# A change to a kernel

A Trainium2 kernel in Tile. Each change is traced through the code before it is run; then its result is given, and at the end why.

## The inputs

From the reference program:

~~~python
D_MODEL = 1024
BATCH = 1
SEQ = 512
DEPTH = 2
GRID_W = 64
CTX_LEN = 256
HEAD_DIM = 64
BRANCH_W = 256
N_BRANCH = 4
A_Q_HEADS = 4
A_KV_HEADS = 2
D_Q_HEADS = 4
D_KV_HEADS = 2
FNET_GROUPS = 4
SGU_GROUPS = 4
GROUP_W = 64
CHUNK = 128
Q_BLOCK = 128
WINDOW = 128
ROPE_BASE = 10000.0
EPS = 1e-6
KV_W = 128
IN_SIZES = (BRANCH_W, KV_W, KV_W, BRANCH_W,
            BRANCH_W, KV_W, KV_W, BRANCH_W,
            BRANCH_W, BRANCH_W,
            BRANCH_W, BRANCH_W, BRANCH_W)
IN_W = 9 * BRANCH_W + 4 * KV_W
CHUNK_2 = 64
ROPE_THETA = 10000.0
NORM_EPS = 1e-6
F32 = jnp.float32
SSM_HEAD_DIM = 64
SSM_HEADS = D_MODEL // SSM_HEAD_DIM
SSM_INNER = SSM_HEADS * SSM_HEAD_DIM
SSM_STATE = 128
SSM_GROUPS = 2
CONV_WIDTH = 4
SSM_CONV_CH = SSM_INNER + 2 * SSM_GROUPS * SSM_STATE
DIFF_HEAD_DIM = 64
DIFF_HEADS = D_MODEL // (2 * DIFF_HEAD_DIM)
DIFF_WIDTH = DIFF_HEADS * 2 * DIFF_HEAD_DIM
EVEN_SIZES = (SSM_INNER, SSM_CONV_CH, SSM_HEADS, DIFF_WIDTH, DIFF_WIDTH, DIFF_WIDTH)
def setup_inputs(seed=0):
    out = dict(first_inputs(seed))
    for name, value in second_inputs(seed + 1).items():
        if name != "x":
            out[name + "_2"] = value
    return out
def setup_inputs(seed=0):
    import zlib
    import numpy as np
    out = dict(_drawn_inputs(seed))
    spreads = {}
    factors = {'ctx': 3.239,
     'norm_w': 6.703,
     'qn_a': 8.0,
     'kn_a': 8.0,
     'qn_d': 8.0,
     'kn_d': 8.0,
     'sink_d': 8.0,
     'b_sp': 8.0,
     'b_merge': 8.0,
     'norm_mix_2': 20.873,
     'ev_conv_b_2': 58.688,
     'ev_d_skip_2': 200.0,
     'ev_gate_norm_2': 64.0,
     'ev_subln_2': 64.0,
     'od_lam_re_2': 64.0,
     'od_lam_im_2': 37.272,
     'od_log_step_2': 42.32,
     'od_b_re_2': 54.544,
     'od_b_im_2': 54.12,
     'od_c_re_2': 53.008,
     'od_c_im_2': 54.224,
     'od_d_skip_2': 64.0,
     'od_b_glu_2': 200.0,
     'od_q_norm_2': 200.0,
     'od_kv_norm_2': 200.0,
     'norm_ffn_2': 34.674,
     'norm_final_2': 186.497,
     'ev_lambdas_2': 3.704}
    for name, (base, spread) in spreads.items():
        noise = np.random.default_rng([zlib.crc32(name.encode()), seed]).standard_normal(out[name].shape)
        drawn = base * np.exp(spread * noise) if base else spread * noise
        out[name] = jnp.asarray(drawn.astype(out[name].dtype))
    for name, factor in factors.items():
        out[name] = (out[name] * factor).astype(out[name].dtype)
    return out
~~~

## The kernel

This version passes the check below. Parts that the changes do not touch are left out, as marked.

~~~python
import itertools
import math
from contextlib import ExitStack, nullcontext
import numpy as np
import concourse.bass as bass
import concourse.tile as tile
from concourse import mybir
F32 = mybir.dt.float32
F32R = mybir.dt.float32r
BF16 = mybir.dt.bfloat16
I32 = mybir.dt.int32
AF = mybir.ActivationFunctionType
ALU = mybir.AluOpType
AX = mybir.AxisListType
PSUM = bass.MemoryType.PSUM
P = 128
# ... lines 17 to 82 left out
class Kern:
    def __init__(self, ctx, tc, I, out, dbg=None):
        self.tc, self.I, self.out, self.dbg = tc, I, out, dbg or {}
        nc = self.nc = tc.nc
        self.V, self.S, self.G, self.T = nc.vector, nc.scalar, nc.gpsimd, nc.tensor
        self.uid = 0
        self.nb, self.hbm, self.ad = {}, {}, {}
# ... lines 90 to 94 left out
        self.wp = pool("wp", 2)
        self.sm = pool("sm", 3)
        self.mm = pool("mm", 2, space=PSUM)
        self.tp = pool("tp", 2, space=PSUM)
        self.banks, self.turn = [(self.mm, "mm")] * 2, 0
        self.urgent = False
    def tl(self, pool, shape, dt=F32, tag="t", bufs=None):
        self.uid += 1
        kw = {} if bufs is None else {"bufs": bufs}
        return pool.tile(list(shape), dt, name=f"{tag}_{self.uid}", tag=tag, **kw)
    def mt(self):
        self.turn += 1
        pool, tag = self.banks[self.turn % len(self.banks)]
        return self.tl(pool, [P, 512], F32, tag)
# ... lines 109 to 113 left out
    def pool(self, st, name, bufs=1, **k):
# ... lines 115 to 122 left out
    def setup(self):
        nc, I = self.nc, self.I
# ... lines 125 to 140 left out
        self.l0p = self.pool(self.st0, "l0", side="right")
# ... lines 142 to 146 left out
        self.toks = [self.load_tok(self.l0p, 0)]
        self.vec_cols(0)
    def setup1(self):
        nc, I = self.nc, self.I
# ... lines 151 to 157 left out
    def setup_cols(self):
# ... lines 159 to 162 left out
        self.G.tensor_copy(mb[:, 0, :], self.ident)
        self.G.tensor_copy(mb[:, 1:3, :], self.mk)
# ... lines 165 to 180 left out
        ps = self.tl(self.tp, [P, 512], F32, "tp")
# ... lines 182 to 186 left out
    def wload(self, src, kt, n, pool=None, tag="w"):
        if pool is None:
            raw, hi, lo = (self.tl(self.wp, [P, kt, n], t, "w" + m) for t, m in ((F32, "raw"), (F32R, "hi"), (F32R, "lo")))
        else:
            raw = self.tl(pool, [P, kt, n], F32, tag + "raw", bufs=1)
            hi, lo = (self.tl(pool, [P, kt, n], F32R, tag + m, bufs=2) for m in ("hi", "lo"))
        if not isinstance(src, list):
            self.nc.sync.dma_start(raw, src)
        else:
            for i, s in enumerate(src):
                self.nc.sync.dma_start(raw[:, :, i * n // len(src):(i + 1) * n // len(src)], s)
        h = (kt + 1) // 2
        with self.tc.high_priority() if self.urgent else nullcontext():
            for a, b, e in ((0, h, self.V), (h, kt, self.G)):
                self.S.copy(hi[:, a:b], raw[:, a:b])
                e.tensor_tensor(lo[:, a:b], raw[:, a:b], hi[:, a:b].bitcast(F32), ALU.subtract)
        return hi, lo
    def mm3(self, ps, lh, ll, rh, rl, first, last):
        self.T.matmul(ps, lh, rh, start=first, stop=False)
        self.T.matmul(ps, lh, rl, start=False, stop=False)
        self.T.matmul(ps, ll, rh, start=False, stop=last)
    def fm(self, ps, w, c0, act, n, m=P, first=True, last=True):
        kt = len(act)
        for k in range(kt):
            self.mm3(ps, w[0][:, k, c0:c0 + m], w[1][:, k, c0:c0 + m], act[k][0][:, :n], act[k][1][:, :n],
                     first and k == 0, last and k == kt - 1)
    def tm(self, ps, w, c0, n, act, t0, m=P, first=True, last=True):
        kt = len(act)
        for k in range(kt):
            self.mm3(ps, act[k][0][:, t0:t0 + m], act[k][1][:, t0:t0 + m], w[0][:, k, c0:c0 + n],
                     w[1][:, k, c0:c0 + n], first and k == 0, last and k == kt - 1)
    def split(self, hi, lo, src, n=None, eng=None):
        self.S.copy(hi, src)
        (eng or self.V).tensor_tensor(lo, src, hi.bitcast(F32), ALU.subtract)
    def rsq(self, src, scale, eps, shape, tag="rsq"):
        V = self.V
# ... lines 223 to 225 left out
        V.tensor_scalar(x, src, scale, eps, ALU.mult, ALU.add)
# ... lines 227 to 229 left out
        for _ in range(3):
# ... lines 231 to 236 left out
        ps = self.tl(self.tp, [P, 512], F32, "tp")
# ... lines 238 to 240 left out
    def add_sq(self, pool, ssq, src, k, tag="sq", bufs=2):
        if k == 0:
            self.S.activation(ssq, src, AF.Square)
            return
        sq = self.tl(pool, [P, src.shape[-1]], F32, tag, bufs=bufs)
        self.S.activation(sq, src, AF.Square)
        (self.V if k == 7 else self.G).tensor_tensor(ssq, ssq, sq, ALU.add)
    def bcast(self, r, nt):
        ps = self.tl(self.tp, [P, 512], F32, "tp")
# ... lines 250 to 253 left out
    def norm_fm(self, tp, xs, n, ssq, w, bias, hi_tag, lo_tag, pool):
# ... lines 255 to 259 left out
        for k in range(8):
# ... lines 261 to 266 left out
            act.append((hi, lo))
            yield
        return act
    def norm_begin(self, w):
        self.nw, self.act = w, []
        self.ssq = self.tl(self.np, [P, 512], F32, "ssq")
    def norm_feed(self, x, pool, tag="sq", bufs=2):
        k = len(self.act)
        hi, lo = self.tl(self.hp, [P, 512], F32R, "hhi"), self.tl(self.hp, [P, 512], F32R, "hlo")
        self.S.activation(hi, x, AF.Copy, scale=self.nw[:, k:k + 1])
        self.V.scalar_tensor_tensor(lo, x, self.nw[:, k:k + 1], hi.bitcast(F32), ALU.mult, ALU.subtract)
        self.act.append((hi, lo))
        self.add_sq(pool, self.ssq, x, k, tag, bufs)
    def norm_units(self):
        pend = []
        n = 0
        while True:
            f = yield
            n += 1
            if f is not None:
                pend.append(f)
# ... lines 288 to 292 left out
            while pend and (f is None or len(pend) > 1):
                pend.pop(0)()
    def silu_c(self):
# ... lines 296 to 299 left out
        self.sT = self.tl(self.cp, [P, 8, 32], F32, "sT")
        self.V.memset(self.sT, 0.0)
        for i in range(2):
            self.V.tensor_scalar(self.sT[:, :, i], t[:, 8 * i:8 * i + 8], 0.5, None, ALU.mult)
    def ada_alloc(self, l):
        ad = self.ad[l] = self.tl(self.cp, [P, 2, 24], F32, f"ada{l}")
        self.nb[l] = {i: (ad[:, i, 8:16], ad[:, i, 0:8], ad[:, i, 16:24]) for i in range(2)}
        hb = self.hbm[l] = self.tl(self.cp, [P, 32], F32, f"hbm{l}")
        self.V.tensor_scalar(hb, self.col("b_merge", l), 0.5, None, ALU.mult)
    def ada(self, l, parts):
        w = self.I["w_ada"][l]
        bad = self.col("b_ada", l)
        ad = self.ad[l]
        ms = [m for m in range(12) if m // 8 in parts]
        def load(m):
            part, k = divmod(m, 8)
            if part == 0:
                src = w[k * P:(k + 1) * P, 0:2048].rearrange("p (a n) -> p a n", a=2)
            else:
                src = w[2 * k * P:2 * (k + 1) * P, 2048:3072].rearrange("(a p) n -> p a n", p=P)
            raw = self.tl(self.wp, [P, 2, 1024], F32, "wraw")
            self.nc.sync.dma_start(raw, src)
            return raw
        ahead = 1
        raws = [load(m) for m in ms[:ahead]]
        ps = None
        for x, m in enumerate(ms):
            if x + ahead < len(ms):
                raws.append(load(ms[x + ahead]))
            raw = raws.pop(0)
            part, k = divmod(m, 8)
            if k == 0:
                ps = self.mt()
            for a in range(2):
                for j in range(2):
                    g, row, n = (2 * a + j, k, 8) if part == 0 else (2 * a + j, 2 * k + a, 4)
                    self.T.matmul(ps[32 * g:32 * g + 32, :], self.sT[:, row, :], raw[:, a, j * 512:(j + 1) * 512],
                                  start=(k == 0), stop=(k == n - 1))
            if m in (7, 11):
                sb = self.tl(self.wp, [P, 512], F32, "wraw")
                self.V.tensor_copy(sb, ps)
                pt = self.tl(self.tp, [P, 512], F32, "tp")
                for b in range(4):
                    self.T.transpose(pt[:, b * P:b * P + P], sb[:, b * P:(b + 1) * P], self.ident)
                ptv = pt.rearrange("p (b r) -> p b r", b=4)
                for i in range(2):
                    for g in range(4):
                        o = 4 * g if part == 0 else 16 + g % 2 * 4
                        dst = ad[:, i, o:o + 4]
                        add = dst if part and g > 1 else bad[:, o:o + 4]
                        self.V.tensor_tensor(dst, ptv[:, :, 32 * g + i], add, ALU.add)
            if m == 7:
                nw = self.col("norm_w", l)
                for i in range(2):
                    self.V.scalar_tensor_tensor(ad[:, i, 8:16], ad[:, i, 8:16], 1.0, nw, ALU.add, ALU.mult)
            yield
    def load_tok(self, pool, which):
        src, nt = (self.I["x"][0], 4) if which == 0 else (self.I["ctx"][0], 2)
        t = self.tl(pool, [P, nt, 1024], F32, f"xtok{which}")
        for a in range(nt):
            self.nc.sync.dma_start(t[:, a], src[a * P:(a + 1) * P])
        return t, nt
    def layer0_norm(self, i, hcp):
        xt, nt = self.toks[i]
        ss = self.tl(self.sm, [P, nt], F32, "l0ss")
        sq = self.tl(self.hp, [P, 1024], BF16, "hhi")
        for t in range(nt):
            self.S.activation(sq, xt[:, t, :], AF.Square, accum_out=ss[:, t:t + 1])
        r = self.rsq(ss, 1.0 / 1024, EPS, [P, nt], "nrm")
        for t in range(nt):
            self.V.tensor_scalar(xt[:, t, :], xt[:, t, :], r[:, t:t + 1], None, ALU.mult)
        n = nt * P
        xn = [self.tl(*((self.xp, [P, 512], F32, "x"), (hcp, [P, 256], F32, "xc"))[i]) for _ in range(8)]
        yield xn, n
        for k in range(8):
            ps = self.tl(self.tp, [P, 512], F32, "tp")
# ... lines 376 to 414 stand in the diff
            self.T.transpose(pt[:, b * P:b * P + P], sb[:, b * P:(b + 1) * P], self.ident)
# ... lines 416 to 479 stand in the diff
                (self.S.copy if br else self.V.tensor_copy)(kvt[br][:, tt, :], pss[tt][:, 256 * br:256 * br + 256])
        return acts, ap, [(t[:, :, 0:128], t[:, :, 128:256]) for t in kvt]
    def block1(self):
        for l in range(2):
            self.layer(l, self.bst, self.hcp)
    def win(self, l, c0, n=256):
        return self.wload(self.I["w_in"][l][:, c0:c0 + n].rearrange("(k p) n -> p k n", p=P), 8, n)
    def layer(self, l, bst, hcp):
        nc, V, S, G, T, I = self.nc, self.V, self.S, self.G, self.T, self.I
        full = l == 0
        ls = ExitStack()
        if not full:
            yp = self.pool(ls, "y1", 8)
        asx = ExitStack()
        ex = ExitStack()
        self.lend(ex)
# ... lines 496 to 502 stand in the diff
            self.setup_cols()
            self.setup2_load()
            self.vst.close()
            self.st0.close()
        else:
            nb = self.nb[1]
            acts, qp, kvs = self.proj_kv(l, asx, self.gc, self.norm_fm(
                self.l1p, self.x, 512, self.ssqs[0], nb[0][0], nb[0][1], "hhi", "hlo", self.hp))
            self.l1st.close()
            bst.close()
            self.np = self.pool(self.ctx, "np", side="right")
        NS = [512, 256]
        streams = (0, 1) if full else (0,)
        if full:
            yx = [self.tl(self.xp, [P, 512], F32, "x") for _ in range(8)]
            yc = [self.tl(hcp, [P, 256], F32, "xc") for _ in range(8)]
        else:
            yx = [self.tl(yp, [P, 512], F32, "y1") for _ in range(8)]
            yc = None
        Y = lambda r, j: [(yx[r * 2 + j], 0)] + ([(yc[r * 2 + j], 1)] if full else [])
        s1 = ExitStack()
        p1 = self.pool(s1, "p1")
        wsp = self.tl(p1, [P, 4, P], F32, "wsp")
        nc.gpsimd.dma_start(wsp, I["w_sp"][l].rearrange("g p q -> p g q"))
        bsp = self.tl(p1, [1, 512], F32, "bsp")
        nc.gpsimd.dma_start(bsp, I["b_sp"][l].rearrange("g p -> (g p)").unsqueeze(0))
        ps = self.tl(self.tp, [P, 512], F32, "tp")
        for g in range(4):
            T.transpose(ps[:, g * P:(g + 1) * P], wsp[:, g, :], self.ident)
        wspT = self.tl(p1, [P, 512], F32, "wspT")
        S.copy(wspT, ps)
        hds = [self.run(self.proj_heads(l, 0, acts, full, qp, kvs[0])), None]
        def second():
            hds[1] = yield from self.proj_heads(l, 1, acts, full, qp, kvs[1])
        side = second()
        def beside(n):
            for _ in range(n):
                next(side, None)
        beside(6 if full else 4)
        self.urgent = True
        wcv = self.win(l, 2304)
        nt1 = 6 if full else 4
        v = self.tl(p1, [P, nt1, 256], F32, "sguv")
        for tt in range(nt1):
            i = 0 if tt < 4 else 1
            ps = self.mt()
            self.tm(ps[:, :256], wcv, 0, 256, acts[i], tt * P if i == 0 else (tt - 4) * P)
# ... lines 550 to 553 left out
        for j in range(2):
            for i in streams:
                ps = self.mt()
                self.fm(ps[:, :NS[i]], wcu, j * P, acts[i], NS[i])
                S.activation(u[i][j], ps[:, :NS[i]], AF.Gelu)
                beside(2)
        for j in range(2):
            for i in streams:
                ps = self.mt()
# ... lines 563 to 583 left out
        for j in range(2):
            for i in streams:
                ps = self.mt()
                self.fm(ps[:, :NS[i]], wbf, j * P, acts[i], NS[i])
                S.copy(fT[i][j], ps[:, :NS[i]])
                beside(4)
        for _ in side:
            pass
        side = self.heads_T(0, 0, hds, tr, full, tkp)
        ps = self.tl(self.tp, [P, 512], F32, "tp")
# ... lines 594 to 597 left out
        G.memset(bd, 0.0)
# ... lines 599 to 602 left out
        pss, g1s = {}, {}
# ... lines 604 to 615 left out
        def tokens(m):
# ... lines 617 to 619 left out
            if t == 0:
                pss[i] = [[self.mt() for _ in range(2)] for _ in range(2)]
            g1, fc = g1s.pop(m)
            for j in range(2):
                for s in range(2):
                    T.matmul(pss[i][j][s][:, :nh], g1[:, j, s * P:(s + 1) * P], fc[:, s, :], start=(t == 0), stop=(t == nt - 1))
            if t < nt - 1:
                return
            for j in range(2):
                y = Y(2, j)[i][0]
                fe = self.tl(p1, [P, 257], F32, "fe")
                S.copy(fe[:, :nh], pss[i][j][0][:, :nh])
                V.tensor_tensor(y[:, :nh], fe[:, :nh], pss[i][j][1][:, :nh], ALU.add)
                V.tensor_tensor(y[:, nh:], fe[:, nh - 2:0:-1], pss[i][j][1][:, nh - 2:0:-1], ALU.subtract)
# ... lines 634 to 639 left out
        at = self.pool(s2, "at", 2, space=PSUM)
        ni = 12 if full else 8
        def gates(rs, pool, tag, bufs, steps):
            for r, c0 in rs:
                w = self.win(l, c0)
                for j in range(2):
                    for i in reversed(streams):
                        n = NS[i]
                        ps = self.mt()
                        for k in range(8):
                            self.mm3(ps[:, :n], w[0][:, k, j * P:(j + 1) * P], w[1][:, k, j * P:(j + 1) * P], *acts[i][k],
# ... lines 651 to 657 left out
                        G.tensor_tensor(y, y, t, ALU.mult)
                        yield
        early, late = ((3, 2560), (2, 1792)), ((0, 512), (1, 1280))
        if full:
            self.ada_alloc(1)
            others = self.every(itertools.chain(self.ada(0, (1,)), self.ada(1, (0, 1))), 2)
# ... lines 664 to 666 left out
        for _ in side:
            pass
# ... lines 669 to 671 left out
        for f in fills:
            for _ in f[3]:
                pass
# ... lines 675 to 685 left out
        def splits():
            for r in (3, 2, 0, 1):
                for j in range(2):
                    for i in reversed(streams):
                        hi = self.tl(mp, [P, NS[i]], F32R, f"yhi{i}")
                        lo = self.tl(mp, [P, NS[i]], F32R, f"ylo{i}")
                        self.split(hi, lo, Y(r, j)[i][0], eng=G)
# ... lines 693 to 695 left out
        for _ in gates(late, mp, "mt{}", 2, False):
            next(side, None)
            for _ in range(1 if full else 2):
                next(sp)
        for _ in side:
            pass
# ... lines 702 to 704 left out
        def merged(i, d):
            hi = self.tl(mp, [P, NS[i]], F32R, f"yhi{i}")
            lo = self.tl(mp, [P, NS[i]], F32R, f"ylo{i}")
            src = (yx, yc)[i][d]
            S.activation(hi, src, AF.Copy, scale=0.25)
            V.scalar_tensor_tensor(lo, src, 0.25, hi.bitcast(F32), ALU.mult, ALU.subtract)
            mact[i][d] = hi, lo
        wm, wb = I["w_merge"][l], I["w_br"][l].rearrange("r w d -> (r w) d")
        for dp in range(4):
            for r in (3, 2, 0, 1):
                wbc = self.wload(wb[r * 256:(r + 1) * 256, dp * 256:dp * 256 + 256].rearrange("(k p) n -> p k n", p=P),
                                 2, 256, wbp, "wb")
                wmc = self.wload(wm[:, r * 1024 + dp * 256:r * 1024 + dp * 256 + 256]
                                 .rearrange("(k p) n -> p k n", p=P), 8, 256)
                for dd, i in [(dd, i) for dd in range(2) for i in reversed(streams)]:
                    next(side, None)
                    d = dp * 2 + dd
                    n = NS[i]
                    pgt = self.mt()
                    self.fm(pgt[:, :n], wmc, dd * P, acts[i], n)
                    py = self.mt()
                    for k in range(2):
                        hi, lo = yhl[i, 2 * r + k]
                        self.mm3(py[:, :n], wbc[0][:, k, dd * P:(dd + 1) * P], wbc[1][:, k, dd * P:(dd + 1) * P],
                                 hi, lo, k == 0, k == 1)
                    t = self.tl(mp, [P, n], F32, f"mt{i}", bufs=2)
# ... lines 731 to 734 left out
                    else:
                        V.scalar_tensor_tensor(t, t, 1.0, py[:, :n], ALU.add, ALU.mult)
                        (V if r == 1 and dp == 3 else G).tensor_tensor(acc, acc, t, ALU.add)
# ... lines 738 to 743 left out
        for _ in side:
            pass
# ... lines 746 to 755 left out
        for dp in range(4):
            w = self.wload(I["w_out"][l][:, dp * 256:dp * 256 + 256].rearrange("(k p) n -> p k n", p=P), 8, 256)
            for i in reversed(streams):
# ... lines 759 to 763 left out
                for dd in range(2):
                    d = dp * 2 + dd
                    ps = self.mt()
                    ahead = full and d == 7 and i == 0
                    for k in range(8):
                        self.mm3(ps[:, :n], w[0][:, k, dd * P:(dd + 1) * P], w[1][:, k, dd * P:(dd + 1) * P], *mact[i][k], k == 0, k == 7)
                        if ahead and k == 4:
                            next(self.gc)
                    if ahead:
                        next(self.gc)
                        next(self.gc)
# ... lines 775 to 784 left out
                    if full:
                        self.add_sq(mp, self.ssqs[i], xn, d, f"mt{i}")
                    else:
                        self.norm_feed(xn, mp, "mt0")
                    if full and d == 6 and i == 0:
                        nb = self.nb[1][1]
                        self.gc = self.norm_fm(self.l1p, new[1], 256, self.ssqs[1], nb[0], nb[1], "chi", "clo", hcp)
                        next(self.gc)
# ... lines 793 to 799 left out
    def proj_kv(self, l, st, gc, gx):
# ... lines 801 to 805 left out
        w.append(self.win(l, 1024))
        for br in range(2):
            for tt in (4, 5):
                ps = self.mt()
                self.tm(ps[:, :256], w[br], 0, 256, hc, (tt - 4) * P)
                S.copy(kvt[br][:, tt, :], ps[:, :256])
                if br or tt == 5:
                    next(gx)
        hx = self.run(gx)
        for br in range(2):
            pss = [self.mt() for _ in range(4)]
            if br == 0:
                for k in range(8):
                    for tt in range(4):
                        hi, lo = (t[:, tt * P:(tt + 1) * P] for t in hx[k])
                        self.mm3(pss[tt][:, :256], hi, lo, w[br][0][:, k, :], w[br][1][:, k, :], k == 0, k == 7)
            for tt in range(4):
                if br:
                    self.tm(pss[tt][:, :256], w[br], 0, 256, hx, tt * P)
                S.copy(kvt[br][:, tt, :], pss[tt][:, :256])
        return [hx, hc], ap, [(t[:, :, 0:128], t[:, :, 128:256]) for t in kvt]
    def proj_heads(self, l, br, acts, full, ap, kv):
        nc, V, S, G, T, I = self.nc, self.V, self.S, self.G, self.T, self.I
# ... lines 829 to 832 left out
        wqk = self.tl(ap, [P, 2, 64], F32, "wqk")
# ... lines 834 to 837 left out
        for tt in range(ntt if full else 4):
            ps = self.mt()
            if tt < 4:
                self.tm(ps[:, :256], w, 0, 256, acts[0], tt * P)
            else:
                self.tm(ps[:, :256], w, 0, 256, acts[1], (tt - 4) * P)
            S.copy(q[:, tt, :], ps[:, :256])
            yield
        for half, src, nh, tts in ((0, q, 4, ntt if full else 4), (1, k, 2, ntt)):
            tab = self.tl(ap, [P, 2, 4, 64], F32, "tab")
            wh = wqk[:, half, :]
            G.tensor_tensor(tab[:, 0], rc, wh.unsqueeze(1).to_broadcast([P, 4, 64]), ALU.mult)
            w5 = wh.rearrange("p (a u d) -> p a u d", a=2, u=2)
            o5, r5 = (x.rearrange("p t (a u d) -> p t a u d", a=2, u=2) for x in (tab[:, 1], rs))
            for a in range(2):
                for u in range(2):
                    G.tensor_tensor(o5[:, :, a, u, :], r5[:, :, a, u, :],
# ... lines 855 to 857 left out
            for tt in range(tts):
                sq = self.tl(ap, [P, 256], F32, "hsq")
                S.activation(sq[:, :w], src[:, tt, :], AF.Square)
                V.tensor_reduce(ss[:, tt * nh:(tt + 1) * nh], sq[:, :w].rearrange("p (h d) -> p h d", d=64), AX.X, ALU.add)
                x = src[:, tt, :].rearrange("p (h d) -> p h d", d=64)
                if tt >= 4:
                    G.tensor_tensor(x, x, wh.unsqueeze(1).to_broadcast([P, nh, 64]), ALU.mult)
                else:
# ... lines 866 to 868 left out
                    for u in range(2):
                        G.tensor_tensor(t5[:, :, :, u, :], x5[:, :, :, 1 - u, :],
# ... lines 871 to 877 left out
            for tt in range(tts):
                x = src[:, tt, :].rearrange("p (h d) -> p h d", d=64)
# ... lines 880 to 883 left out
    def heads_T(self, br, kv, hds, tr, full, ap):
        V, S, T = self.V, self.S, self.T
        q, k, _ = hds[br]
        kk = self.tl(ap, [P, 2, 768], F32R, "tk", bufs=2)
        for t0, t1_ in ((0, 4), (4, 6)):
# ... lines 889 to 893 left out
            self.split(a[0:64, 0], a[0:64, 1], ps[0:64, :n])
# ... lines 895 to 897 left out
        for h in (2 * kv, 2 * kv + 1):
# ... lines 899 to 908 left out
            tq.append(t)
        tr[br, kv] = tq, kk[:, 0], kk[:, 1]
    def attn1(self, l, hds, tr, Y, full, ap, at, fills):
        nc, V, S, G, T = self.nc, self.V, self.S, self.G, self.T
# ... lines 913 to 915 left out
        def scores(m):
            br, i, pair, qi, j = items[m]
            for f in fills:
                first, last, rate, gen, done = f
# ... lines 920 to 923 left out
                elif m >= first:
                    for _ in range(rate):
                        next(gen, None)
            tq, kh, kl = tr[br, pair]
            if i == 1:
                segs, c0 = [(512, 512, 256, ())], 512
            elif br == 0:
                segs, c0 = [(0, 0, 512, ()), (512, 512, 256, ())], 0
            else:
                b0, b1 = max(qi - 1, 0), min(qi + 2, 4)
                nl = (b1 - b0) * P
                c0 = 512 - nl
                mk = []
                if b0 < qi:
                    mk.append((c0, self.mb_prev))
                if b1 > qi + 1:
                    mk.append((512 - P, self.mb_next))
                segs = [(c0, b0 * P, nl, mk), (512, 512, 256, ())]
# ... lines 942 to 945 left out
            for pc, kc, w, mk in segs:
                T.matmul(sc[:, pc:pc + w], tq[j][:, q0:q0 + P], kh[:, kc:kc + w], start=True, stop=False)
                T.matmul(sc[:, pc:pc + w], tq[j][:, q0:q0 + P], kl[:, kc:kc + w], start=False, stop=not mk)
                for x, (mc, mask) in enumerate(mk):
# ... lines 950 to 954 left out
            V.tensor_reduce(mx, sc[:, c0:c1], AX.X, ALU.max, negate=True)
# ... lines 956 to 958 left out
            S.activation(e[:, c0:c1], sc[:, c0:c1], AF.Exp, bias=mx, accum_out=st["sum"][:, qi, j:j + 1])
            st[m] = (e, kts, st["sum"])
        def transposes(m):
            e, kts, sums = st[m]
            pt = self.tl(ap, [P, 6, P], F32, "pt", bufs=4)
            for g0 in range(0, len(kts), 4):
                grp = kts[g0:g0 + 4]
                tp = self.tl(self.tp, [P, 512], F32, "tp")
                for x, (pc, _) in enumerate(grp):
# ... lines 968 to 971 left out
        def values(m):
            br, i, pair, qi, _ = items[m]
            if qi == 0:
                st["po"] = self.mt()
# ... lines 976 to 978 left out
            for x, (_, kt) in enumerate(kts):
# ... lines 980 to 986 left out
    def normalised(self, out, po, sums, nq, pool, tag, bufs=None):
# ... lines 988 to 997 left out
    def run(self, gen):
        while True:
            try:
                next(gen)
# ... lines 1002 to 1004 left out
        for _ in gen:
# ... lines 1006 to 1012 left out
class Kern2(Kern):
    def sincos(self, pool, ang, shape, sin_out, cos_out, tag):
        V = self.V
        tl = lambda n: self.tl(pool, shape, F32, tag + n, bufs=1)
# ... lines 1017 to 1057 left out
        V = self.V
# ... lines 1059 to 1063 left out
        hi = 0.693359375
# ... lines 1065 to 1073 left out
    def rope_tables(self, tp):
        V, I = self.V, self.I
# ... lines 1076 to 1087 left out
        for c, s, h, src in ((self.c2, self.s2, 32, slice(None)), (self.c3, self.s3, 16, slice(0, 32, 2))):
            yield
            for u in range(2):
                V.tensor_copy(c[:, :, u * h:(u + 1) * h], cs[:, :, src])
            V.tensor_scalar(s[:, :, 0:h], sn[:, :, src], -1.0, None, ALU.mult)
            V.tensor_copy(s[:, :, h:2 * h], sn[:, :, src])
    def rope_tm(self, pool, x, nh, half, cs, sn, out, tag):
        V, G = self.V, self.G
        d = 2 * half
        t = self.tl(pool, [P, 4, nh, d], F32, tag)
        for u in range(2):
            o, i = slice(u * half, u * half + half), slice((1 - u) * half, (2 - u) * half)
            G.tensor_tensor(t[:, :, :, o], x[:, :, :, i], sn[:, :, o].unsqueeze(2).to_broadcast([P, 4, nh, half]), ALU.mult)
        V.tensor_tensor(x, x, cs.unsqueeze(2).to_broadcast([P, 4, nh, d]), ALU.mult)
        V.tensor_tensor(out, x, t, ALU.add)
    def wsrc(self, w, c0, n, k0=0, kt=8):
        return w[k0 * P:(k0 + kt) * P, c0:c0 + n].rearrange("(k p) n -> p k n", p=P)
    def residual(self, act, w, k0=0, scale=None, feed=None, pool=None):
        kt = len(act)
        V = self.V
        for dp in range(4):
            wc = self.wload(self.wsrc(w, dp * 256, 256, k0, kt), kt, 256)
            for dd in range(2):
                ps = self.mt()
# ... lines 1112 to 1115 left out
                else:
# ... lines 1117 to 1120 left out
                    self.G.tensor_tensor(x, x, t, ALU.add)
# ... lines 1122 to 1131 left out
        V = self.V
# ... lines 1133 to 1139 left out
        V = self.V
# ... lines 1141 to 1155 left out
    def even(self):
        nc, V, S, G, T, I = self.nc, self.V, self.S, self.G, self.T, self.I
# ... lines 1158 to 1160 left out
        next(units)
# ... lines 1162 to 1169 left out
        at = self.pool(ds, "dat", 3, space=PSUM)
        pop = self.pool(ds, "dpo", 1, space=PSUM)
        qkv, hT, st = {}, {}, {}
        def proj(g):
            raws = []
            for c0 in (2576, 3600):
                raw = self.tl(dp, [P, 4, 4, 64], F32, "draw", bufs=4)
                wc = self.wload(self.wsrc(w, c0 + 256 * g, 256), 8, 256)
                for tt in range(4):
                    ps = self.mt()
                    self.tm(ps[:, :256], wc, 0, 256, act, tt * P)
                    units.send(lambda tt=tt, ps=ps, raw=raw: S.activation(
                        raw[:, tt].rearrange("p h d -> p (h d)"), ps[:, :256], AF.Copy, scale=self.rx[:, tt:tt + 1]))
                    yield
                raws.append(raw)
            units.send(None)
            q, k = raws
# ... lines 1187 to 1189 left out
            wc = self.wload(self.wsrc(w, 4624 + 256 * g, 256), 8, 256)
            for tt in range(4):
                ps = self.mt()
# ... lines 1193 to 1201 left out
        def head(hd, part):
# ... lines 1203 to 1208 left out
            self.split(kk[0:64, 0], kk[0:64, 1], ps[0:64])
# ... lines 1210 to 1216 left out
            hT.setdefault(hd, []).append((t, kk[:, 0], kk[:, 1]))
        def gates(chunks, pool, tmp, steps):
            for ch in chunks:
                wc = self.wload(self.wsrc(w, 256 * ch, 256), 8, 256)
                for j in range(2):
                    ps = self.mt()
                    for k in range(8):
                        self.mm3(ps, wc[0][:, k, j * P:(j + 1) * P], wc[1][:, k, j * P:(j + 1) * P], *act[k], k == 0, k == 7)
# ... lines 1225 to 1231 left out
                    z.append(zt)
                    yield
        def scores(m):
            hd, qi = divmod(m, 4)
            if qi == 0 and hd % 2 == 0:
                for _ in fill[0]:
                    pass
# ... lines 1239 to 1243 left out
            for part, (tq, kh, kl) in enumerate(hT[hd]):
# ... lines 1245 to 1253 left out
                es.append(e)
            st[m] = es
            st["s", m] = st["sum"]
            for _ in range(2):
                next(fill[0], None)
# ... lines 1259 to 1276 left out
        def values(m):
            hd, qi = divmod(m, 4)
            vg = qkv[hd // 2][2]
            if qi == 0:
                st["po"] = self.tl(pop, [P, 512], F32, "dpo")
# ... lines 1282 to 1290 left out
            G.tensor_tensor(sq, on, on, ALU.mult)
            st["on", hd] = on, sq
        def norms(m):
# ... lines 1294 to 1296 left out
            r0 = self.tl(self.sm, [P, 4], F32, "dr0")
            V.reciprocal(r0, st["s", m][:, 0, :])
            V.tensor_tensor(ss, ss, r0, ALU.mult)
            V.tensor_tensor(ss, ss, r0, ALU.mult)
            r = self.rsq(ss, 1.0 / P, EPS, [P, 4], "dr")
            V.tensor_tensor(r, r, r0, ALU.mult)
            V.tensor_tensor(on, on, r.unsqueeze(2).to_broadcast([P, 4, P]), ALU.mult)
        def outputs(m):
# ... lines 1305 to 1310 left out
            yb.append(y)
        fill = [proj(0)]
        for _ in fill[0]:
            pass
        nlam, sub = self.lam[:, 0:1], self.lam[:, 1:2]
        self.pipeline(32, ((scores, 0, 1), (combine, 1, 1), (transposes, 2, 1), (values, 3, 1), (norms, 4, 4), (outputs, 6, 4)))
# ... lines 1317 to 1326 left out
        for b in cvb:
            G.memset(b[:, 0:3], 0.0)
        for ch in range(6):
            wc = self.wload(self.wsrc(w, 1024 + 256 * ch, 256), 8, 256)
# ... lines 1331 to 1346 left out
        ps = self.mt()
# ... lines 1348 to 1356 left out
        for _ in gates((1, 2, 3), xsp, (cvp, [P, 512], F32, "cth"), False):
# ... lines 1358 to 1385 left out
        for _ in side:
# ... lines 1387 to 1396 left out
        for _ in self.residual(ya, I["ev_w_out_2"][0], 0, scale=factor, feed=rp, pool=rp):
# ... lines 1398 to 1401 left out
        nc, V, S, I = self.nc, self.V, self.S, self.I
# ... lines 1403 to 1435 left out
    def ssd(self, mp, m1, xs, bT, cT, dt, z, side, done):
        nc, V, S, G, T, I = self.nc, self.V, self.S, self.G, self.T, self.I
# ... lines 1438 to 1440 left out
        ps = self.tl(self.tp, [P, 512], F32, "tp")
# ... lines 1442 to 1526 left out
    def ffn(self, i, last):
        nc, V, S, G, T, I = self.nc, self.V, self.S, self.G, self.T, self.I
# ... lines 1529 to 1561 left out
        xt, nw, ssq, sqs = [], [], [], {}
        if last:
            xt = [self.tl(self.hp, [P, 512], F32, "hhi") for _ in range(8)]
            nw = [self.tl(self.hp, [P, 512], F32, "hlo") for _ in range(2)]
# ... lines 1566 to 1578 left out
        for dp in range(3 if last else 4):
            pss = [self.mt() for _ in range(2)]
# ... lines 1581 to 1591 left out
        if last:
            for th in range(2):
                c = slice(256 * th, 256 * th + 256)
                pss = [self.mt() for _ in range(2)]
                order = chunks if th == 0 else chunks[::-1]
                for n, (k0, kt) in enumerate(order):
# ... lines 1598 to 1600 left out
                    for j in range(2):
                        self.fm(pss[j][:, :256], wcs[k0], j * P, [(h[:, c], l[:, c]) for h, l in a[k0:k0 + kt]], 256,
                                first=n == 0, last=n == 2)
# ... lines 1604 to 1623 left out
class Kern3(Kern2):
    def cmul(self, eng, pool, shape, are, aim, bre, bim, ore, oim, tag, conj=False):
# ... lines 1626 to 1642 left out
    def s5_alloc(self):
        dp = self.ctx.enter_context(self.tc.tile_pool(name="s5d", bufs=1, space=bass.MemoryType.DRAM))
# ... lines 1645 to 1648 left out
    def s5_coef(self, pool):
        nc, V, S, G, T, I = self.nc, self.V, self.S, self.G, self.T, self.I
# ... lines 1651 to 1661 left out
        ps = self.tl(self.tp, [P, 512], F32, "tp")
# ... lines 1663 to 1703 left out
        for ub in range(4):
# ... lines 1705 to 1758 left out
            for u in range(4):
                for o in range(2):
                    r0 = 64 * (u % 2) + 32 * o
# ... lines 1762 to 1768 left out
    def odd(self):
        nc, V, S, G, T, I = self.nc, self.V, self.S, self.G, self.T, self.I
# ... lines 1771 to 1801 left out
        for ch, (c0, n) in enumerate(((512, 256), (768, 256), (1024, 160))):
# ... lines 1803 to 1877 left out
        ps = self.tl(self.tp, [P, 512], F32, "tp")
        for tt in range(4):
# ... lines 1880 to 1927 left out
        first = [heads(0), heads(1)]
        for tt, _ in enumerate(up(0)):
# ... lines 1930 to 1937 left out
        at = self.pool(as_, "mat", 3, space=PSUM)
        pop = self.pool(as_, "mpo", 1, space=PSUM)
# ... lines 1940 to 1943 left out
        def scores(m):
            pr, qi, j = m // 8, m // 2 % 4, m % 2
# ... lines 1946 to 1971 left out
        def values(m):
            pr, qi = m // 8, m // 2 % 4
# ... lines 1974 to 1995 left out
        for _ in range(3):
# ... lines 1997 to 2004 left out
        for pb in range(2):
# ... lines 2006 to 2008 left out
            pss = [self.mt() for _ in range(2)]
            for u in range(4):
                for ri in range(3):
                    for o, g2 in ((0, 0), (1, 1), (0, 1), (1, 0)):
                        g = g2 * 16 + o * 8 + pb * 4 + u
                        dst = pss[o][64 * g2:64 * g2 + 64, u * P:(u + 1) * P]
# ... lines 2015 to 2048 left out
        for _ in range(4):
# ... lines 2050 to 2066 left out
        for _ in side:
            pass
        self.norm_begin(self.col("norm_ffn_2", 1))
        for _ in self.residual(yc, I["od_w_out_2"][0], 0, feed=gp):
# ... lines 2071 to 2081 left out
def program(tc, I, out, dbg=None):
# ... lines 2083 to 2091 left out
def kernel(**inputs):
# ... lines 2093 to 2097 left out
    I = {n: nc.dram_tensor(f"in_{n}", a.shape, mybir.dt.from_np(a.dtype), kind="ExternalInput").ap()
# ... lines 2099 to 2104 left out
~~~

## The check

Each version is built for the chip and then run in the instruction-level simulator with its race detector on. The run must end, and the outputs must be finite and agree with the reference within bounds. A version can fail by a data race, a semaphore race, a deadlock, NaN or inf, wrong values, a read of memory that it has not written, or a refusal by the build. The simulator fills memory that was never written with NaN and refuses most reads of bytes that still belong to an earlier tile. Tile gives a tile its slot at its first write; tiles of one tag take their slots in the order in which the code first writes them, while other ready work may be reordered; a deadlock over slots is found when the kernel is built. The race detector takes semaphore waits and drains, with what follows from them, as order. Queue order serves between TensorE's matmuls and transposes, except in the row-tile case below; on another engine it does not order a compute instruction's write after an earlier compute instruction's read, whatever the distance. It also counts as data races, when nothing orders them, two engines on one PSUM bank and 32-partition quadrant, reads included; two matmuls from different row tiles of one tiling mode into one bank and quadrant; and two Pool instructions in which different Q7 cores both read or both write the same 16 partitions, the cores being counted from each operand's start partition. A wait on an engine's compute instruction covers its earlier compute instructions. Most reads of SBUF or PSUM bytes last written under another tensor's name are refused, padding included.

## Change 1, to the kernel above

~~~diff
--- before.py
+++ after.py
@@ -376,39 +376,43 @@
             for t in range(nt):
                 self.T.transpose(ps[:, t * P:(t + 1) * P], xt[:, t, k * P:(k + 1) * P], self.ident)
             (self.S.copy if k % 2 else self.V.tensor_copy)(xn[k], ps[:, :n])
-            if k == 3:
+            if k in (1, 3):
                 yield
         yield
-    def ada0(self, h, pool):
-        w = self.I["w_ada"][0][:, 0:2048].rearrange("p (a h n) -> p a h n", a=2, h=2)[:, :, h, :]
+    def ada0(self, k0, nk, pool):
+        w = self.I["w_ada"][0][:, 0:2048].rearrange("p (a n) -> p a n", a=2)[:, :, k0 * P:(k0 + nk) * P]
+        n = nk * P
         bad, nw = self.col("b_ada", 0), self.col("norm_w", 0)
         ad = self.ad[0]
-        def load(k):
-            raw = self.tl(pool, [P, 2, 512], F32, "ada", bufs=4)
-            self.nc.sync.dma_start(raw, w[k * P:(k + 1) * P])
-            return raw
         raws = []
-        if h == 0:
-            for k in (0, 2):
-                raw = self.tl(self.wp, [P, 2, 2, 512], F32, "wraw")
-                for r in range(2):
-                    self.nc.sync.dma_start(raw[:, r], w[(k + r) * P:(k + r + 1) * P])
-                    raws.append(raw[:, r])
-        n0 = len(raws)
-        raws += [load(k) for k in range(n0, n0 + 4)]
+        def load(per, slot, tag, bufs=None):
+            raw = self.tl(slot, [P, per, 2, n], F32, tag, bufs=bufs)
+            for r in range(per):
+                m = len(raws)
+                self.nc.sync.dma_start(raw[:, r], w[m * P:(m + 1) * P])
+                raws.append(raw[:, r])
+        for _ in range(2 if k0 == 0 else 4):
+            if k0 == 0:
+                load(4, self.wp, "wraw")
+            else:
+                load(4 // nk, pool, "ada", 4)
         yield
-        ps = self.mt() if h == 0 else self.tl(self.tp, [P, 512], F32, "tp")
-        for k2 in range(4):
-            for r in range(2):
-                raw = raws.pop(0)
+        ps = self.tl(self.tp, [P, 512], F32, "tp") if k0 else self.mt()
+        step = 8 // nk
+        for m in range(8):
+            raw = raws[m]
+            if nk == 2:
+                self.T.matmul(ps[32 * (m % 4):32 * (m % 4) + 32, :], self.sT[:, m, :], raw.rearrange("p a n -> p (a n)"),
+                              start=(m < 4), stop=(m >= 4))
+            else:
                 for a in range(2):
-                    g = 2 * r + a
-                    self.T.matmul(ps[32 * g:32 * g + 32, :], self.sT[:, 2 * k2 + r, :], raw[:, a, :], start=(k2 == 0), stop=(k2 == 3))
-            if n0 == 0 and k2 < 2:
-                raws += [load(k) for k in (2 * k2 + 4, 2 * k2 + 5)]
-            if k2 < 3:
+                    g = 2 * (m % 2) + a
+                    self.T.matmul(ps[32 * g:32 * g + 32, :], self.sT[:, m, :], raw[:, a, :], start=(m < 2), stop=(m >= 6))
+            if nk == 4 and m < 4:
+                load(1, pool, "ada", 4)
+            if m in (1, 3, 5):
                 yield
-        sb = self.tl(pool, [P, 2, 512], F32, "ada", bufs=4)[:, 0]
+        sb = self.tl(pool, [P, 512], F32, "ada", bufs=4) if k0 else self.tl(self.wp, [P, 512], F32, "wraw")
         self.V.tensor_copy(sb, ps)
         pt = self.tl(self.tp, [P, 512], F32, "tp")
         for b in range(4):
@@ -416,64 +420,85 @@
         ptv = pt.rearrange("p (b r) -> p b r", b=4)
         for g in range(4):
             for i in range(2):
-                o = 8 * (g % 2) + 4 * h
-                dst = ad[:, i, o:o + 4]
-                self.V.tensor_tensor(dst, ptv[:, :, 32 * g + i], bad[:, o:o + 4] if g < 2 else dst, ALU.add)
-        o = 4 * h
+                src = ptv[:, :, 32 * g + i]
+                if nk == 2:
+                    src = src.rearrange("p (a k) -> p a k", a=2)
+                    dst, add = (x.rearrange("p (a k) -> p a k", a=2)[:, :, k0:k0 + 2] for x in (ad[:, i, 0:16], bad[:, 0:16]))
+                    first = g == 0
+                else:
+                    o = 8 * (g % 2) + k0
+                    dst, add = ad[:, i, o:o + 4], bad[:, o:o + 4]
+                    first = g < 2
+                self.V.tensor_tensor(dst, src, add if first else dst, ALU.add)
+        o = 8 + k0
         for i in range(2):
-            self.V.scalar_tensor_tensor(ad[:, i, 8 + o:12 + o], ad[:, i, 8 + o:12 + o], 1.0, nw[:, o:o + 4], ALU.add, ALU.mult)
+            self.V.scalar_tensor_tensor(ad[:, i, o:o + nk], ad[:, i, o:o + nk], 1.0, nw[:, k0:k0 + nk], ALU.add, ALU.mult)
     def proj_kv0(self, ada, st, hcp):
         ap = self.pool(st, "qkv")
         kvt = [self.tl(ap, [P, 6, 256], F32, "hkv", bufs=2) for _ in range(2)]
         acts, res = [[], []], []
         norms = [self.layer0_norm(i, hcp) for i in range(2)]
-        def inputs(i, h):
+        parts = ((0, 2), (2, 2), (4, 4))
+        w_kv = lambda r0, r1, c0: self.I["w_in"][0][r0:r1, c0:c0 + 256].rearrange("(k p) n -> p k n", p=P)
+        def inputs(i, p):
             xn, n = res[i]
             a, b, _ = self.nb[0][i]
-            for k in range(4 * h, 4 * h + 4):
+            k0, nk = parts[p]
+            for k in range(k0, k0 + nk):
                 hi, lo = (self.tl((self.hp, hcp)[i], [P, n], F32R, "hc"[i] + m) for m in ("hi", "lo"))
                 self.V.tensor_scalar(xn[k], xn[k], a[:, k:k + 1], b[:, k:k + 1], ALU.mult, ALU.add)
                 self.split(hi, lo, xn[k], eng=self.G if k % 2 else self.V)
                 acts[i].append((hi, lo))
-        def products(i, h):
-            for k in range(4):
+        def products(i, p):
+            k0, nk = parts[p]
+            for k in range(k0, k0 + nk):
                 for tt in ((0, 1, 2, 3), (4, 5))[i]:
-                    hi, lo = (t[:, tt % 4 * P:(tt % 4 + 1) * P] for t in acts[i][4 * h + k])
-                    self.mm3(pss[tt], hi, lo, w[0][:, k, :], w[1][:, k, :], h + k == 0, h == 1 and k == 3)
+                    hi, lo = (t[:, tt % 4 * P:(tt % 4 + 1) * P] for t in acts[i][k])
+                    self.mm3(pss[tt], hi, lo, w[0][:, k % 4, :], w[1][:, k % 4, :], k == 0, k == 7)
                 yield
-        def weights(h):
-            return self.wload([self.I["w_in"][0][512 * h:512 * h + 512, c0:c0 + 256].rearrange("(k p) n -> p k n", p=P)
-                               for c0 in (256, 1024)], 4, 512)
+        raw, *w = (self.tl(self.wp, [P, 4, 512], t, "w" + m) for t, m in ((F32, "raw"), (F32R, "hi"), (F32R, "lo")))
+        def fetch(p):
+            for c, c0 in enumerate((256, 1024)):
+                self.nc.sync.dma_start(raw[:, 2 * p:2 * p + 2, 256 * c:256 * c + 256], w_kv(256 * p, 256 * p + 256, c0))
+        ada1, ada2 = (self.ada0(*parts[p], self.l0p) for p in (1, 2))
         res.append(next(norms[0]))
         next(norms[0])
+        fetch(0)
+        next(ada1)
+        fetch(1)
         for _ in ada:
             pass
-        w = weights(0)
-        self.toks.append(self.load_tok(self.l0p, 1))
+        self.split(w[0][:, 0:2], w[1][:, 0:2], raw[:, 0:2])
         inputs(0, 0)
         pss = [self.mt() for _ in range(6)]
-        ada = self.ada0(1, self.l0p)
-        next(ada)
-        pr = products(0, 0)
-        next(pr)
         next(norms[0])
-        next(pr)
-        next(ada)
+        self.toks.append(self.load_tok(self.l0p, 1))
+        for _ in products(0, 0):
+            next(ada1)
+        for _ in ada1:
+            pass
+        self.split(w[0][:, 2:4], w[1][:, 2:4], raw[:, 2:4], eng=self.G)
+        inputs(0, 1)
+        next(ada2)
+        next(norms[0])
         res.append(next(norms[1]))
         next(norms[1])
+        next(norms[1])
+        for _ in products(0, 1):
+            next(ada2)
         inputs(1, 0)
-        next(ada)
-        for _ in pr:
+        inputs(1, 1)
+        next(norms[1])
+        for _ in products(1, 0):
+            next(ada2, None)
+        for _ in ada2:
             pass
-        next(norms[1])
-        for _ in ada:
+        for _ in products(1, 1):
             pass
-        for _ in products(1, 0):
-            pass
-        w = weights(1)
-        inputs(0, 1)
-        inputs(1, 1)
-        for _ in itertools.chain(products(0, 1), products(1, 1)):
+        w = self.wload([w_kv(512, 1024, c0) for c0 in (256, 1024)], 4, 512)
+        inputs(0, 2)
+        inputs(1, 2)
+        for _ in itertools.chain(products(0, 2), products(1, 2)):
             pass
         for tt in range(6):
             for br in range(2):
@@ -496,7 +521,7 @@
         if l == 0:
             self.silu_c()
             self.ada_alloc(0)
-            ada = self.ada0(0, self.l0p)
+            ada = self.ada0(0, 2, self.l0p)
             next(ada)
             self.setup1()
             acts, qp, kvs = self.proj_kv0(ada, asx, hcp)
~~~

### Trace

1. The diff in order.
 - `layer0_norm`: one extra yield, after k=1.
 - `ada0`: now takes (k0, nk). New loads go to tag "wraw" (`wp`, 2 slots) or "ada" (`l0p`, 4 slots). New matmul grouping, and `sb` moves to "wraw" for k0=0.
 - `ada0` tail: dst/add indices cover four columns, strided when nk=2.
 - `proj_kv0`: three parts (0,2), (2,2), (4,4). `raw`, `w` come from "wraw", "whi", "wlo" with `fetch` and `split` by halves. The order of norms, ada1, ada2, inputs and products changes.
 - `layer`: the call becomes `ada0(0, 2, self.l0p)`.

2. Yields of `layer0_norm`: (xn, n), after k=1, after k=3, after k=7, so four.
 - norms[0] is advanced by `res.append(next(norms[0]))`, one `next`, one after `pss`, and one after `next(ada2)`: four, no StopIteration.
 - xn[0:2] exist before `inputs(0, 0)`, xn[2:4] before `inputs(0, 1)`, and xn[4:8] before `inputs(0, 2)`.
 - norms[1] has three calls before `inputs(1, 0)`/`inputs(1, 1)`, giving k 0..3, then a fourth before `inputs(1, 2)`.
 - `self.toks[1]` is appended before the first call on norms[1]. Closed.

3. Loads of part 0: n=256, w is [1024, 2, 256].
 - Two calls `load(4, self.wp, "wraw")` make [P,4,2,256] F32, 8192 bytes, the size of the previous [P,2,2,512].
 - m=len(raws) runs 0..7, each DMA [128,2,256] to `raw[:, r]`.
 - Part 1: `4 // 2` = 2 per tile, four tiles of 4096 bytes, m 0..7.
 - Part 2: one per tile, four tiles first. `if nk == 4 and m < 4` then adds one after each of m=0..3, rows 4..7. At m=4, raws has 8 entries.
 - The inner `m` of `load` is its own local. Closed.

4. Matmuls for nk=2: `raw.rearrange("p a n -> p (a n)")` on [P,2,256] with strides 256 and 1 merges to 512 columns.
 - Trip m=0: quadrant 0, sT row 0, start. Trip m=3: quadrant 3, start. Trip m=4: quadrant 0, no start, stop. Trip m=7: quadrant 3, stop.
 - Does one start erase another group? The Trainium skill's PSUM page says `first_mm` clears only the bank on the quadrants written. Each quadrant has exactly one start, its first matmul, so no.
 - All use K=128, hence one row tile, so the row-tile bank conflict does not arise.
 - All 128 partitions of `ps` are written before `tensor_copy(sb, ps)`.

5. Matmuls for nk=4: g=2*(m%2)+a. For g=0, m=0,2,4,6 with start at 0 and stop at 6. For g=3, m=1,3,5,7 with a=1, start at 1 and stop at 7. Every group has one start.

6. Does the tail reach the right columns?
 - pt block b holds columns b*128.. of the 512. For nk=2, columns are (a, 256), so b=2a+kk. `src.rearrange("p (a k) -> p a k", a=2)` gives [a,kk].
 - dst is `ad[:, i, 0:16]` viewed as [2,8], columns k0..k0+1: columns k0, k0+1, 8+k0, 9+k0. Shapes are [P,2,2] for all three operands.
 - g=0 adds `bad`; g=1..3 add dst, summing the four partial row sets (m, m+4). Total rows 0..7 once each.
 - For nk=4, g%2=a and o=8a+4; g<2 adds bias, and g=2,3 add the odd rows.
 - The scale update touches ad 8+k0..8+k0+nk with nw k0..k0+nk: 8..9, 10..11, 12..15. Every scale column gets the +1 exactly once.
 - VectorE reads `pt` as its only PSUM input; `bad` and dst are in SBUF.

7. "wraw" slots, two. First writes in code order: W1, W2 (ada0 part 0), then `raw` by `fetch(0)`, then `sb` of part 0, then the later `wload`.
 - Could `fetch(0)`, written before ada's matmuls, block them? `raw` needs W1 free, which needs matmuls m=0..3. Those need sT, W1 and an mm bank, none of which depends on `raw` or on a later sync DMA.
 - `sb` then needs W2 free, after m=4..7. Its copy comes after all matmuls anyway.
 - `raw` keeps its slot until the second split. No wraw user stands between `sb` and the final `wload` in `proj_kv0`; ada1 and ada2 take `sb` from "ada".
 - The body of `setup1` is left out. It runs after W1/W2 and before `raw`, as it also did before `weights(0)`. No cycle in what is printed.

8. "ada" slots, four. ada1 loads A1..A4, then its `sb` A5, needing A1 free after its matmuls.
 - ada2 is first advanced only after ada1 is exhausted: A6..A9 wait for A2..A5, all of whose readers come earlier.
 - A10 waits for one of A6..A9; the matmul of m=0 precedes its load. The last `sb` needs one freed slot.
 - Tag size stays 4096 bytes: [P,2,2,256] and [P,1,2,512], with the [P,512] `sb` smaller. No space growth.

9. Generator counts. `products(0, 0)` yields at k=0,1, so `next(ada1)` runs m=0,1 then m=2,3, and the following loop runs the rest. ada2: `next(ada2)` loads; `products(0, 1)` gives m=0..3. `products(1, 0)` first gives m=4,5, then m=6,7 and the tail, ending with the default `None`. No uncaught StopIteration.

10. PSUM slots of "tp", two. ada1's `ps` is held during `products(0, 0)` and its `pt` takes the other; no norm transpose is written between.
 - ada2's `ps` is held while `next(norms[1])` does k=4..7: each uses the other slot and frees it by a copy that does not depend on ada2.
 - `pt` of ada2 comes last. No cycle.
 - mm tiles: one for part 0 and then six for `pss`, the same number and first-write order (0..3, then 4,5) as earlier. The lent banks are set up in omitted lines.

11. Weights. `raw, *w` makes w=[hi, lo].
 - `fetch(p)` writes rows 2p..2p+1, columns 256c..256c+255, from [128,2,256]. fetch(0) and fetch(1) fill [P,4,512] fully.
 - The first split reads 0:2, the second 2:4 with GpSimd on SBUF operands only.
 - products part 0 uses k%4=0,1; part 1 uses 2,3. `w = self.wload(...)` rebinds before part 2, where k=4..7 maps to 0..3 of rows 512..1023.
 - No old generator is still running at the rebind: `products(1, 1)` is exhausted. "whi"/"wlo" have two slots and the second pair takes the free one.
 - Start is at k==0 and stop at k==7, each once per tile of `pss`.

12. Modulation timing: `inputs(0, 0)` reads columns 0,1 after `for _ in ada`; `inputs(0, 1)` reads 2,3 after ada1; `inputs(i, 2)` reads 4..7 after ada2. `inputs(1, 0)` and `inputs(1, 1)` come after `inputs(0, 1)`, so after ada1. No column is read unwritten.

13. "hhi" pressure: when norm 1's `sq` is written, acts[0] holds four tiles (parts 0 and 1), the count the former half 0 held. The remaining four follow in part 2. The slot count is in omitted lines, but demand is equal. "chi"/"clo" also keep their order of eight.

14. Forecast. No fault follows from any step. The riskiest new access is the early `fetch(0)` write into "wraw", ahead of ada's matmuls. It closes because, among the "wraw" tiles, `self.T.matmul(ps[32 * (m % 4)...` depends only on W1/W2, loaded earlier. The next riskiest is the strided `dst` for nk=2, closed by the count in step 6. A residual risk sits in the omitted `lend`, `setup1` and pool sizes. The version is expected to pass.

Verdict before the run: it passes the check (chance of passing: 88 in 100).

### Result

The version passed the check.

## Why change 1 passed

A near version deadlocked:

~~~text
DeadlockException: Deadlock detected!
Tile ada_57_240 (needed by I-241, InstTensorCopy from kernel.py::416) is waiting for a slot of tag 'ada' of pool 'l05' (bufs=4); all of that tag's slots are held by ada_52_217, ada_53_220, ada_54_223, ada_55_226.
Tile tab_194_974 (needed by I-975, InstTensorTensor from kernel.py::874) is waiting for a slot of tag 'tab' of pool 'qkv31' (bufs=1); all of that tag's slots are held by tab_179_904.
Tile wqk_210_1044 (needed by I-1045, InstDMACopy from kernel.py::859) is waiting for a slot of tag 'wqk' of pool 'qkv31' (bufs=1); all of that tag's slots are held by wqk_169_737.
[cut]
~~~

From that version to this one:

~~~diff
--- before.py
+++ after.py
@@ -413,5 +413,5 @@
             if m in (1, 3, 5):
                 yield
-        sb = self.tl(pool, [P, 2, 512], F32, "ada", bufs=4)[:, 0]
+        sb = self.tl(pool, [P, 512], F32, "ada", bufs=4) if k0 else self.tl(self.wp, [P, 512], F32, "wraw")
         self.V.tensor_copy(sb, ps)
         pt = self.tl(self.tp, [P, 512], F32, "tp")
~~~

The weak point is the slot for part 0's `sb`. `next(ada1)` fills all four "ada" slots before `for _ in ada` writes that `sb`.

In the near version `sb` also took tag "ada". The message names that copy (I-241, InstTensorCopy) waiting on `ada_57_240`, with `ada_52_217` to `ada_55_226` holding every slot. By the order of `tl` calls those are ada1's four loads; 56 is part 0's `ps`.

They are released only by ada1's matmuls, which write `ps = self.tl(self.tp, [P, 512], F32, "tp") if k0`. Tiles of one tag are first written in code order (the stated slot rule). Part 0's `pt`, also "tp", precedes that `ps`, and its transposes read `sb`. So `sb` waits on the ada1 loads, they wait on ada1's `ps`, it waits on `pt`, and `pt` waits on `sb`. The message prints only the first link; the "tp" link is read from the code and is the likely closure.

The passing line sends part 0's copy to `self.tl(self.wp, [P, 512], F32, "wraw")`. That tag has two slots: matmuls m=0..3 free the first for `raw`, m=4..7 free the second for `sb`. None of these needs an ada1 matmul.

On a chip. No chip run of this version is shown, and a pass in the simulator leaves that open.

The trace in hindsight. The forecast was right. Step 7 decides it: it walks W1, W2, `raw`, `sb` through two "wraw" slots and finds each release independent of later work. Step 8 correctly gives A1..A4 to ada1 and A5 to its own `sb`, but does not say that part 0's `sb` in "ada" would close a cycle through "tp". Step 14 ranks the early `fetch(0)` as riskiest; the near run points to the `sb` slot instead. Step 10 starts its "tp" count at ada1's `ps` and omits the preceding `pt` of part 0. Steps 7, 10 and 13 leaned on omitted `setup1`, `lend` and pool sizes; the pass settles these for build and simulator.

To carry over. When a generator's loads are issued ahead of another generator's tail, check that the tail takes no slot from the tag those loads fill, and follow the release through the order of first writes in every other tag the two share.
